# A change to a kernel

A Trainium2 kernel in Tile. Each change is traced through the code before it is run; then its result is given, and at the end why.

## The inputs

From the reference program:

~~~python
D_MODEL = 1024
BATCH = 1
SEQ = 1024
DEPTH = 2
DEC_BATCH = 8
DEC_SEQ = 8
PAST_LEN = 8192
PAGE_SIZE = 128
N_EVEN = (DEPTH + 1) // 2
N_ODD = DEPTH // 2
CONV_W = 4
NORM_EPS = 1e-6
RWKV_HEADS = 8
RWKV_HD = 64
RWKV_W = RWKV_HEADS * RWKV_HD
DECAY_LORA = 64
AAA_LORA = 64
GATE_LORA = 128
RWKV_PROJ = 3 * RWKV_W + DECAY_LORA + AAA_LORA + GATE_LORA
RWKV_GN_EPS = 64e-5
GDN_HEADS = 4
GDN_HD = 128
GDN_W = GDN_HEADS * GDN_HD
GDN_QKV = 3 * GDN_W
GDN_PROJ = GDN_QKV + GDN_W + 2 * GDN_HEADS
GDN_CHUNK = 64
EVEN_PROJ = RWKV_PROJ + GDN_PROJ
MIX_W = RWKV_W + GDN_W
LRU_W = D_MODEL
LRU_HEADS = 8
LRU_BW = LRU_W // LRU_HEADS
LRU_C = 8.0
D_FF = 4 * D_MODEL
kernel_name = 'rwkv7_gdn_rglru_hybrid_step'
_first_inputs = setup_inputs
_narrow_inputs = setup_inputs
~~~

The reference program's inputs, by name, type and shape:

~~~text
x_prompt: float32 [1, 1024, 1024]
x_sample: float32 [8, 8, 1024]
state_rwkv: float32 [1, 8, 8, 64, 64]
state_rwkv_shift: float32 [1, 8, 1792]
state_gdn: float32 [1, 8, 4, 128, 128]
state_gdn_conv: float32 [1, 8, 3, 1536]
state_lru: float32 [1, 8, 1024]
state_lru_conv: float32 [1, 8, 3, 1024]
norm_mix: float32 [2, 1024]
norm_mlp: float32 [2, 1024]
norm_final: float32 [1024]
w_in_even: float32 [1, 1024, 3848]
w_out_even: float32 [1, 1024, 1024]
rwkv_mu: float32 [1, 1792]
rwkv_w0: float32 [1, 512]
rwkv_w2: float32 [1, 64, 512]
rwkv_a0: float32 [1, 512]
rwkv_a2: float32 [1, 64, 512]
rwkv_g2: float32 [1, 128, 512]
rwkv_k_k: float32 [1, 512]
rwkv_k_a: float32 [1, 512]
rwkv_r_k: float32 [1, 8, 64]
rwkv_ln_w: float32 [1, 512]
rwkv_ln_b: float32 [1, 512]
gdn_conv_w: float32 [1, 4, 1536]
gdn_A_log: float32 [1, 4]
gdn_dt_bias: float32 [1, 4]
gdn_norm_w: float32 [1, 128]
w_in_odd: float32 [1, 1024, 2048]
w_out_odd: float32 [1, 1024, 1024]
lru_conv_w: float32 [1, 4, 1024]
lru_conv_b: float32 [1, 1024]
lru_wa: float32 [1, 8, 128, 128]
lru_ba: float32 [1, 8, 128]
lru_wi: float32 [1, 8, 128, 128]
lru_bi: float32 [1, 8, 128]
lru_L: float32 [1, 8, 128]
mlp_up: float32 [2, 1024, 4096]
mlp_down: float32 [2, 4096, 1024]
~~~

## The kernel

This version passes the check below. Parts that the changes do not touch are left out, as marked.

~~~python
import math
from contextlib import ExitStack
from itertools import chain
import numpy as np
import concourse.bass as bass
import concourse.tile as tile
from concourse import mybir
F32 = mybir.dt.float32
F32R = mybir.dt.float32r
AF = mybir.ActivationFunctionType
ALU = mybir.AluOpType
AX = mybir.AxisListType
PSUM = bass.MemoryType.PSUM
DRAM = bass.MemoryType.DRAM
P = 128
# ... lines 16 to 30 left out
def const_layout():
# ... lines 32 to 35 left out
    parts = {
# ... lines 37 to 53 left out
        "sq": (j // 8 == np.arange(8)[None, :]),
# ... lines 55 to 68 left out
MIX = {"in": (14 * P, 1), "sq": (512, 1), "cs": (512, 1), "ee": (520, 1), "av": (512, 1), "kk": (512, 1),
       "bk": (1536, 1), "ga": (1024, 2), "lb": (256, 2), "tb": (256, 2), "rb": (256, 1), "tbtmp": (256, 1),
       "tinv": (512, 3), "qq": (512, 2), "lam": (32, 3), "sg": (P, 3), "ar": (1024, 3), "bonus": (512, 2),
       "uv": (1024, 3), "gr": (1024, 3), "bkt": (1024, 3), "r3": (512, 2), "xg": (512, 2), "s1": (256, 1),
       "yv": (512, 2), "d2": (512, 1), "gS": (512, 2), "gsm": (64, 4),
# ... lines 74 to 79 left out
class Kern:
    def __init__(self, tc, a, o, es, stop=None, dbg=None):
# ... lines 82 to 88 left out
        self.psc = pool("psc", 2, space=PSUM)
# ... lines 90 to 93 left out
        self.dr = pool("dr", space=DRAM)
# ... lines 95 to 100 left out
    def mt(self, tag, n=None):
        c, bufs = MIX[tag]
        bufs = self.more.get(tag, bufs)
        return self.ep.tile([P, c], F32, name=tag, bufs=bufs)[:, :n or c]
# ... lines 105 to 109 left out
    def c(self, k, rows=P):
        o, n = C1000[k]
        return self.ct[:rows, o:o + n] if o < NCONST else self.cg[:rows, o - NCONST:o - NCONST + n]
# ... lines 113 to 117 left out
    def tt(self, out, a, b, op):
        return self.nc.vector.tensor_tensor(out, a, b, op)
    def stt(self, out, a, s, b, op0, op1, **kw):
        return self.nc.vector.scalar_tensor_tensor(out, a, s, b, op0, op1, **kw)
    def mm(self, out, l, r, start=True, stop=True, **kw):
        return self.nc.tensor.matmul(out, l, r, start=start, stop=stop, **kw)
    def tr(self, out, in_, rows=P, base=0):
        return self.nc.tensor.transpose(out, in_, self.c("ident")[base:base + rows, base:base + rows])
    def bank(self, pool=None):
        return (pool or self.psa).tile([P, 512], F32, name="m")
    def setup(self):
        nc, a = self.nc, self.a
        self.et = self.cst.tile([P, 4], F32, name="et")
        for i, e in enumerate((1e-6, 64e-5, 1e-6, 0.0)):
            nc.vector.memset(self.et[:, i:i + 1], e)
        self.ct = self.cst.tile([P, NCONST], F32, name="ct")
        nv = sum(n for _, n in VEC)
        self.vt = self.cst.tile([P, nv + 96], F32, name="vt")
        self.voff = {}
    def setup_vec(self, vp):
        nc, a = self.nc, self.a
        nv = sum(n for _, n in VEC)
# ... lines 140 to 193 left out
    def wload(self, src, kt, f):
        return self.wsplit(self.wraw(src, kt, f), f)
    def wraw(self, src, kt, f):
        out = []
        step = min(kt, max(1, 512 // f))
        for k in range(0, kt, step):
            m = min(step, kt - k)
# ... lines 201 to 249 left out
    def norm(self, h, wname, l):
        xs = self.xtiles()
        self.rs = [None, None]
        for hf, (c0, n, _) in enumerate(HALVES):
            for _ in self.norm_half(hf, lambda f: h[f][:, c0:c0 + n], [x[hf] for x in xs], 8 * l, wname,
                                    self.mid(n), lambda c, m: self.mid(m), ((0, n),)):
                pass
        return xs
    def norm_half(self, hf, h, xs, i, wname, acc, tmp, parts):
        nc = self.nc
        c0, n, chs = HALVES[hf]
        for f in range(8):
# ... lines 262 to 267 left out
            else:
                for o, m in parts:
                    sq = tmp(o, m)
                    self.act(sq, src[:, o:o + m], AF.Square)
                    self.tt(acc[:, o:o + m], acc[:, o:o + m], sq, ALU.add)
            self.stt(lo, src, w, hi.bitcast(F32), ALU.mult, ALU.subtract)
            yield
# ... lines 275 to 285 left out
        for cc, m in chs:
            ps = self.bank()
            o = cc
            while o < cc + m:
# ... lines 290 to 293 left out
                self.mm(ps[:, o - cc:o - cc + k], r[:q, t:t + 1].to_broadcast([q, P]),
# ... lines 295 to 319 left out
    def norm_x(self, xi, h, xs):
# ... lines 321 to 323 left out
        for i, t in enumerate(ts):
# ... lines 325 to 331 left out
        for i, t in enumerate(ts):
# ... lines 333 to 336 left out
        pools = (self.psa, self.psc)
# ... lines 338 to 354 left out
    def ahead(self, f0, f1):
        nc = self.nc
        up = self.a["mlp_up"][0].rearrange("(k p) f -> p k f", p=P)
        for f in range(f0, f1):
            w = self.pre.pop(("up", f), None) or self.wload(up[:, :, f * P:(f + 1) * P], 8, P)
            out = self.mid(TA) if f >= AHEAD[1] else self.mt("fpo", TA)
            for c, m in CH[:2]:
                ps = self.dense(w, 0, P, self.xm, c, m)
                self.relu2(out[:, c:c + m], ps, c, m)
                yield
# ... lines 365 to 405 left out
    def mlp_down(self, l, h, mb):
        down = self.a["mlp_down"][l].rearrange("(k p) f -> p k f", p=P)
        for blk in range(8):
            mids = []
            for j in range(4):
                mh, ml = self.big(F32R), self.big(F32R)
                for c0, n, _ in HALVES:
# ... lines 413 to 422 left out
    def up_fast(self, es, l, h, mb, w_out, ys, xa):
# ... lines 424 to 428 left out
        sp = self.pool(es, "sq")
# ... lines 430 to 432 left out
        ops = [[{} for _ in range(4)] for _ in range(2)]
# ... lines 434 to 443 left out
        def places(half):
            if half == 0:
                for i in range(12):
                    yield [xq.tile([P, 288], F32R, name=f"xe{p}{i}", bufs=1) for p in "hl"]
                for x, y in self.xhalf(self.xpb, TA):
                    for o in (0, 288):
                        yield x[:, o:o + 288], y[:, o:o + 288]
            else:
                for i in chain(range(16, 28), (14, 15), range(14)):
                    x = pair(i)
                    yield x[:, :256], x[:, 256:]
        places = [places(0), places(1)]
        def factors(half):
            for c0, n in pairs[half]:
                acc = self.r(c0, n)
                for f in range(8):
                    src = h[f][:, c0:c0 + n]
                    sq = acc if f == 0 else tmp(n)
                    self.act(sq, src, AF.Square)
                    if f:
                        self.tt(acc, acc, sq, ALU.add)
# ... lines 465 to 475 left out
                for t in range(nt):
                    m = min(P, n - t * P)
                    self.mm(ps[:, t * P:t * P + m], r[:m, t:t + 1].to_broadcast([m, P]), self.c("ident", m)[:, :m])
                self.act(acc, ps[:, :n])
                yield
        def operands(half, ks):
            (a0, n), (b0, _) = pairs[half]
# ... lines 483 to 485 left out
            def part(x, scale=None):
                hi, lo = [t[:, :n] for t in next(places[half])]
# ... lines 488 to 493 left out
            for name in ("B11", "T2", "B21", "T3", "T1", "T4", "B22"):
                for k in ks:
# ... lines 496 to 520 left out
                    yield
        w_out = w_out.rearrange("(k p) f -> p k f", p=P)
        xs = list(zip(xa, xb))
        first = chain(*[operands(0, (k,)) for k in range(4)])
        second = chain(operands(1, (0,)), operands(1, (1,)), operands(1, (2, 3)))
        steps = lambda g, n: [None for _, _ in zip(range(n), g)]
# ... lines 527 to 535 left out
        for hf, (c0, n, chs) in enumerate(HALVES):
            for i, f in enumerate(order):
# ... lines 538 to 548 left out
        fac = chain(factors(0), factors(1))
        def weights(j):
            r11, r12 = self.wraw(up[:, :, 2 * j * P:(2 * j + 1) * P], 8, P)
            r21, r22 = self.wraw(up[:, :, (2 * j + 1) * P:(2 * j + 2) * P], 8, P)
            s1, s2 = [sp.tile([P, 512], F32, name="sw", bufs=2) for _ in range(2)]
            yield self.wsplit([r11], P)
            self.tt(s1, r21, r22, ALU.add)
            self.tt(s2, s1, r11, ALU.subtract)
            yield self.wsplit([s2], P)
            yield self.wsplit([r12], P)
            self.tt(r21, r11, r21, ALU.subtract)
            yield self.wsplit([r21], P)
            self.tt(s2, r12, s2, ALU.subtract)
            yield self.wsplit([s1], P)
            yield self.wsplit([r22], P)
            yield self.wsplit([s2], P)
# ... lines 565 to 570 left out
        def product(j, w, i, half):
            name, b, start = (("B11", "A", 1), ("T2", "B", 1), ("B21", "A", 0), ("T3", "B", 0), ("T1", "C", 1),
                              ("T4", "B", 0), ("B22", "C", 0))[i]
            (a0, n), (b0, _) = pairs[half]
            if start:
                banks[half][b] = self.bank({"A": self.psd, "B": self.psc, "C": self.psa}[b])
            ps = banks[half][b][:, :n]
            for k in range(4):
                (wh, wl), (xh, xl) = w[k], ops[half][k][name]
                for t, (l_, r_) in enumerate(((wh, xh), (wh, xl), (wl, xh))):
# ... lines 581 to 601 left out
        for i, w in enumerate(chain(weights(0), (None, None))):
# ... lines 603 to 612 left out
        for j in range(1, 16):
            for i, w in enumerate(weights(j)):
# ... lines 615 to 653 left out
    def lru(self, h):
        nc, a = self.nc, self.a
        xs = self.norm(h, "norm_mix", 1)
        ys_d = self.dr.tile([P, 8, T], F32, name="yl")
# ... lines 658 to 672 left out
        hh = {}
        def xb(u):
# ... lines 675 to 690 left out
            for c0, n in CHN:
                for g, (t, b) in enumerate(((tr_, "bah"), (ti, "bih"))):
# ... lines 693 to 764 left out
    def final(self, h, t):
# ... lines 766 to 771 left out
        for g, ps in enumerate(pss):
# ... lines 773 to 779 left out
        for g, ps in enumerate(pss):
# ... lines 781 to 785 left out
    def scratch(self, name, cols, zero):
        t = self.dr.tile([P, cols], F32, name=name)
# ... lines 788 to 790 left out
    def blockinv(self, nb, lb, put, get):
# ... lines 792 to 795 left out
        with self.tc.high_priority(PRI):
            for j in range(15):
                r = 15 - j
                tv = tmp[:nb, :r * (j + 1)].rearrange("p (i k) -> p i k", k=j + 1)
                self.tt(tv, lb[:nb, j, j + 1:16, None].to_broadcast([nb, r, j + 1]),
                        tb[:nb, j:j + 1, 0:j + 1].to_broadcast([nb, r, j + 1]), ALU.mult)
                self.tt(tb[:nb, j + 1:16, 0:j + 1], tb[:nb, j + 1:16, 0:j + 1], tv, ALU.subtract)
            nc.vector.tensor_copy(rb[:nb], tb[:nb].rearrange("p i k -> p k i"))
        put(1, tb)
        put(2, rb)
# ... lines 806 to 809 left out
    def tick(self, n=1):
        self.credit += n * self.rate
        while self.credit >= 1:
            self.credit -= 1
            next(self.fill, None)
    def drain(self):
        for _ in self.fill:
            pass
    def even(self):
        nc, a = self.nc, self.a
        self.win = a["w_in_even"][0].rearrange("(k p) f -> p k f", p=P)
        self.gd = self.dr.tile([P, 12, T], F32, name="gd")
        self.gz = self.dr.tile([P, 4, T], F32, name="gz")
        self.gb = self.dr.tile([8, T], F32, name="gb")
        self.rd = [self.dr.tile([P, 14, n], F32, name=f"rd{h}") for h, (_, n, _) in enumerate(HALVES)]
        self.rn = [self.dr.tile([8, n], F32, name=f"rn{h}") for h, (_, n, _) in enumerate(HALVES)]
        self.yg = self.dr.tile([P, 4, T], F32, name="yg")
        self.yr = self.dr.tile([P, 4, T], F32, name="yr")
        self.hp = self.dr.tile([P, 8, T], F32, name="hp")
        self.ma = self.dr.tile([P, AHEAD[2], TA], F32, name="ma")
# ... lines 830 to 844 left out
        with es, self.tc.tile_pool(name="xin", bufs=1, reuse_waits="tile") as xi, \
                self.tc.tile_pool(name="ph1", bufs=1, reuse_waits="tile") as p1:
# ... lines 847 to 849 left out
            self.load_x(xi)
            self.norm_x(xi, 0, xa)
            self.setup_vec(xi)
            for i, k in enumerate(("gdn_A_log", "gdn_dt_bias")):
                src = a[k]
                nc.sync.dma_start(self.ht[:, i, :], bass.AP(tensor=src.tensor, offset=src.offset, ap=[[0, P], [1, 4]]))
            self.rows_in(self.shl, a["state_rwkv_shift"].rearrange("a s d -> (a s) d"), 14, 8)
            g = self.shifted(0)
            for _ in range(6):
                next(g)
            self.norm_x(xi, 1, xb)
            for _ in g:
                pass
            self.gdn_bg()
            nc.gpsimd.dma_start(self.cg, a["consts"][:, NCONST:])
            self.rows_in(self.cvl, a["state_gdn_conv"].rearrange("a s j d -> (a s j) d"), 12, 24)
            for g in (self.delta_in(0), self.delta_z(0)):
                for _ in g:
                    pass
            z = p1.tile([P, 576], F32, name="z")
            nc.gpsimd.memset(z, 0.0)
            self.rscr = [[self.scratch(f"rs{i}{j}", 520, z if j else None) for j in range(3)] for i in range(3)]
            self.gscr = [[self.scratch(f"gs{i}{j}", 516, z if j else None) for j in range(3)] for i in range(2)]
        with self.tc.tile_pool(name="mix", bufs=1, reuse_waits="tile") as ep:
            self.ep, self.more = ep, {}
            W = self.rwkv_start()
            G = self.gdn_start(self.gdn_rates(sp))
            self.credit = 0
            self.fill, self.rate = self.shifted(1), SHIFT_RATE
            for stage in ORDER:
                if stage == "d":
                    self.drain()
                    self.rows_out(self.sho, 14, 9, [(0, 1, self.o["rwkv_shift_p"][0]),
                                                    (1, 9, self.o["rwkv_shift_s"][0])])
                    self.fill, self.rate = self.delta_in(1), DELTA_RATE
                elif stage == "z":
                    self.drain()
                    self.rows_out(self.cvo, 12, 27, [(0, 3, self.o["gdn_conv_p"][0, 0]),
                                                     (3, 27, self.o["gdn_conv_s"][0].rearrange("s j d -> (s j) d"))])
                    self.fill, self.rate = self.delta_z(1), Z_RATE
                elif stage == "o":
                    self.drain()
                    self.fill, self.rate = self.out_half(0), OUT_RATE
                elif stage == "u":
                    self.drain()
                    self.fill, self.rate = chain(self.up_start(), self.ahead(0, AHEAD[0])), UP_RATE
                elif stage[0] == "r":
                    self.rwkv(int(stage[1]), W)
# ... lines 898 to 906 stand in the diff
                                               [:, :, f * P:(f + 1) * P], 8, P)
        keep.close()
    def up_start(self):
        xs = self.xhalf(self.xpb, TA)
        self.rs = [None, None]
        for f, (_, lo) in enumerate(xs):
            self.nc.sync.dma_start(lo.bitcast(F32), self.hp[:, f, :TA])
        yield from self.norm_half(0, lambda f: xs[f][1].bitcast(F32), xs, 0, "norm_mlp", self.mt("fth", TA),
                                  lambda o, m: self.mt("fpp", m), CH[:2])
        self.xm = [(x, x) for x in xs]
    def shifted(self, h):
        nc = self.nc
        c0, n, chs = HALVES[h]
        ss = self.mt("fth", n)[:8]
        todo = []
        for t in self.order:
            pp = self.mt("fpp")
            px = None if h else self.mt("fps").rearrange("p (s t) -> p s t", s=8)[:, :, :9]
            out = self.mt("fpo", n)
            if h == 0:
                nc.gpsimd.memset(pp[:, 0:1], 0.0)
                nc.gpsimd.tensor_copy(px[:, :, 0], self.shl[:, t, :])
            else:
                nc.gpsimd.tensor_copy(pp[:, 0:1], self.edge[:, t:t + 1])
            w = self.pre.pop(t * P, None) or self.wload(self.win[:, :, t * P:(t + 1) * P], 8, P)
            for c, m in chs:
                self.evac(pp, px, 1, self.dense(w, 0, P, self.xs, c, m), c, m, c0, c0 + 512)
                while todo:
                    todo.pop(0)()
                    if t == 12 and not todo:
                        self.act(ss, ss, AF.Sqrt, bias=self.et[:8, 0:1])
                        nc.vector.reciprocal(ss, ss)
                        nc.sync.dma_start(self.rn[h], ss)
                if c < chs[-1][0]:
                    yield
            segs = [(out[:, :512], pp[:, 1:513], pp[:, :512])]
            if h == 0:
                nc.gpsimd.tensor_copy(self.edge[:, t:t + 1], pp[:, 512:513])
                nc.gpsimd.tensor_copy(self.sho[:, t, 1:9], px[:, :, 8])
                segs.append((out[:, 512:].rearrange("p (s t) -> p s t", t=8), px[:, :, 1:9], px[:, :, 0:8]))
            else:
                nc.gpsimd.tensor_copy(self.sho[:, t, 0:1], pp[:, 512:513])
            for dst, cur, prev in segs:
                self.act(dst, cur, AF.Copy, scale=self.v("omu", t))
                self.stt(dst, prev, self.v("rwkv_mu", t), dst, ALU.mult, ALU.add)
            nc.sync.dma_start(self.rd[h][:, t, :], out)
            if 4 <= t < 8:
                todo += [self.head_squares(t, c - c0, m, ss, out[:, c - c0:c - c0 + m]) for c, m in chs]
            yield
    def head_squares(self, t, o, m, ss, x):
        sq = self.mt("fpp", m)
        self.act(sq, x, AF.Square, scale=self.v("rwkv_k_k", t - 4))
        def add():
            ps = self.bank(self.psd)
            self.mm(ps[:8, :m], self.c("heads")[:, 8 * (t - 4):8 * (t - 3)], sq)
# ... lines 962 to 978 left out
    def delta_in(self, h):
# ... lines 980 to 983 left out
        for slot, t in enumerate((4, 5, 6, 7, 0, 1, 2, 3, 8, 9, 10, 11)):
# ... lines 985 to 993 left out
            for c, m in chs:
                self.evac(pp, px, 3, self.dense(w, 0, P, self.xs, c, m), c, m, c0, c0 + 512)
                if c < chs[-1][0]:
                    yield
# ... lines 998 to 1005 left out
            yield
    def delta_z(self, h):
        nc = self.nc
        c0, n, chs = HALVES[h]
        for hd in range(4):
            w = self.wload(self.win[:, :, (26 + hd) * P:(27 + hd) * P], 8, P)
            out = self.mt("fpo", n)
            for c, m in chs:
                self.act(out[:, c - c0:c - c0 + m], self.dense(w, 0, P, self.xs, c, m), AF.Copy, scale=0.5)
                if c < chs[-1][0]:
                    yield
            self.silu(out)
            nc.sync.dma_start(self.gz[:, hd, c0:c0 + n], out)
            yield
    def out_half(self, h):
# ... lines 1021 to 1024 left out
        else:
            xs = [self.ep.tile([P, 1024], F32R, name="xo", tag=t, bufs=MIX[t][1]) for t in ("ar", "uv", "gr", "bkt") * 2]
# ... lines 1027 to 1033 left out
        for f in range(8):
# ... lines 1035 to 1042 left out
            for c, m in chs:
# ... lines 1044 to 1049 left out
                if c < chs[-1][0]:
                    yield
            nc.sync.dma_start(self.hp[:, f, c0:c0 + n], xe)
            yield
    def gdn_rates(self, sp):
# ... lines 1055 to 1060 left out
        for bs, (c0, n, _) in zip(((0, 1, 2, 3, 8), (4, 5, 6, 7)), HALVES):
# ... lines 1062 to 1075 left out
        self.tt(tmp, bt[:, :, 4:8], ht[:, 1:2, :].to_broadcast([P, 9, 4]), ALU.add)
        self.softplus(flat(gg), flat(tmp), 36)
        self.stt(gg, gg, -1.0, ht[:, 0:1, :].to_broadcast([P, 9, 4]), ALU.mult, ALU.mult)
# ... lines 1079 to 1093 left out
        self.tt(gms, gg[:64, 8, :, None].to_broadcast([64, 4, 8]),
                self.c("sq", 64)[:, None, :].to_broadcast([64, 4, 8]), ALU.mult)
        ps = self.bank()
        self.mm(ps[:, :32], self.c("ones", 64), gms.rearrange("p h s -> p (h s)"))
        egs = sp.tile([P, 4, 8], F32, name="egs", bufs=1)
        self.act(egs, ps[:, :32].rearrange("p (h s) -> p h s", s=8), AF.Exp)
        nc.vector.tensor_scalar(negc, egc, -1.0, None, op0=ALU.mult)
        return dict(beta=beta, gg=gg, gc=gc, egc=egc, edl=edl, egl=egl, egs=egs, negc=negc)
# ... lines 1102 to 1106 left out
    def gdn(self, b, X):
        R = self.gdn_block(X["n"], b, X)
# ... lines 1109 to 1118 left out
    def gdn_block(self, n, b, X):
# ... lines 1120 to 1123 left out
        G = self.mt("ar", 8 * m).rearrange("p (a t) -> p a t", a=8)
        nc.sync.dma_start(G, self.gd[:, 0:8, c0:c0 + m])
        V = self.mt("sq", 4 * m).rearrange("p (a t) -> p a t", a=4)
# ... lines 1127 to 1129 left out
        kv = self.mt("uv")
        kt, vk = h4(kv[:, :512]), h4(kv[:, 512:])
# ... lines 1132 to 1134 left out
        nq = self.mt("bkt")
        nt, o1 = h4(nq[:, :512]), h4(nq[:, 512:])
        qr = self.mt("gr")
        qk, r3 = h4(qr[:, :512]), h4(qr[:, 512:])
        for i in range(2):
            p = self.bank()
            for hd in range(4):
                self.tr(p[:m, hd * P:(hd + 1) * P], G[:, 4 * i + hd, :])
            if i == 0:
                self.act(kt[:m], h4(p[:m]))
# ... lines 1145 to 1153 left out
        for hd in range(4):
            self.tr(pv[:m, hd * P:(hd + 1) * P], V[:, hd, :])
        self.tt(vk[:m], h4(pv[:m]), iq[:m, 0:4, None].to_broadcast([m, 4, P]), ALU.mult)
        dd = h4(self.mt("cs"))
        pg = self.bank()
        for hd in range(4):
            self.mm(pg[:m, hd * m:(hd + 1) * m], X["gg"][:m, b, hd:hd + 1].to_broadcast([m, m]),
                    self.c("uts" if samp else "ut", m)[:, :m])
        for hd in range(4):
# ... lines 1163 to 1165 left out
        for i in range(2):
            gv = self.bank()[:m, :4 * m].rearrange("p (h a i) -> p h a i", h=2, a=2)
            for h in range(2):
                hd = 2 * i + h
                self.mm(gv[:, h], G[:, hd, :], G[:, hd:hd + 5:4, :])
# ... lines 1171 to 1185 left out
        def put(i, src):
            nc.sync.dma_start(scr[i](0, blocks), src[:nb])
# ... lines 1188 to 1191 left out
        t, r = self.blockinv(nb, lb, put, get)
# ... lines 1193 to 1195 left out
        else:
# ... lines 1197 to 1201 left out
            for lev, mk in enumerate(("g1", "g2", "g3")):
                q = h4(self.mt("qq"))
                self.tt(q, prod(nt, t), self.c(mk)[:, None, :].to_broadcast([P, 4, P]), ALU.mult)
# ... lines 1205 to 1209 left out
        return dict(m=m, c0=c0, G=G, kt=kt, vk=vk, rq=rq, w=w, qk=qk, r=r, o1=o1, v1=nt, sm=sm)
    def gdn_mid(self, b, R, X, p1, p2):
        nc = self.nc
        m, w = R["m"], R["w"]
        h4 = lambda x: x.rearrange("p (h d) -> p h d", h=4)
        bc = lambda x: x[:, :, None].to_broadcast([m, 4, P])
        x = h4(self.mt("d2"))
        for hd in range(4):
            self.stt(x[:m, hd], p1[:m, hd * P:(hd + 1) * P], X["negc"][:m, b, hd:hd + 1], R["vk"][:m, hd],
                     ALU.mult, ALU.add)
        o1, v1 = R["o1"], R["v1"]
        for hd in range(4):
            self.act(o1[:m, hd], p2[:m, hd * P:(hd + 1) * P], AF.Copy, scale=X["egc"][:m, b, hd:hd + 1])
        pu = self.bank(self.psc)
        for hd in range(4):
            self.mm(pu[:m, hd * P:(hd + 1) * P], R["r"][:m, hd, :m], x[:m, hd])
        self.tt(x[:m], h4(pu[:m]), bc(w[:m, 1]), ALU.mult)
        for hd in range(4):
            self.act(v1[:m, hd], pu[:m, hd * P:(hd + 1) * P], AF.Copy, scale=w[:m, 0, hd:hd + 1])
        return x
    def gdn_chain(self, b, R, X, S):
        nc = self.nc
        G = R["G"]
        p1, p2 = self.bank(self.psc), self.bank(self.psc)
        for hd in range(4):
            self.mm(p1[:, hd * P:(hd + 1) * P], G[:, hd, :], S[:, hd, :])
        for hd in range(4):
            self.mm(p2[:, hd * P:(hd + 1) * P], G[:, 4 + hd, :], S[:, hd, :])
        sn = self.mt("gS").rearrange("p (h d) -> p h d", h=4)
        for hd in range(4):
            self.act(sn[:, hd], S[:, hd], AF.Copy, scale=X["egl"][:, b, hd:hd + 1])
        v2 = self.gdn_mid(b, R, X, p1, p2)
        p3 = self.bank(self.psc)
        for hd in range(4):
            self.mm(p3[:, hd * P:(hd + 1) * P], R["kt"][:, hd, :], v2[:, hd, :])
        self.tt(sn, sn, p3.rearrange("p (h d) -> p h d", h=4), ALU.add)
        return sn
    def gdn_sample(self, R, X):
        nc, a = self.nc, self.a
        G, m = R["G"], R["m"]
        sts = []
        for hd, tag in enumerate(("ar", "uv", "gr", "bkt")):
            sts.append(self.mt(tag).rearrange("p (s v) -> p s v", s=8))
            nc.gpsimd.dma_start(sts[hd], a["state_gdn"][0, :, hd].rearrange("s k v -> k s v"))
        p1, p2 = self.bank(self.psc), self.bank(self.psc)
        for hd in range(4):
            fv = self.bank(self.psp)[:, :P].rearrange("p (a t) -> p a t", a=2)
            for s in range(8):
                self.mm(fv[:, :, s * 8:(s + 1) * 8], sts[hd][:, s, :], G[:, hd:hd + 5:4, s * 8:(s + 1) * 8])
            fs = self.mt("s1", 128).rearrange("p (a t) -> p a t", a=2)
            nc.vector.tensor_copy(fs, fv)
# ... lines 1261 to 1277 stand in the diff
        h4 = lambda x: x.rearrange("p (h d) -> p h d", h=4)
        p4 = self.bank(self.psp)
        for hd in range(4):
            self.mm(p4[:m, hd * P:(hd + 1) * P], R["qk"][:m, hd, :m], R["v1"][:m, hd])
        ot = R["o1"]
        Z = self.mt("yv", 4 * m).rearrange("p (a t) -> p a t", a=4)
        nc.sync.dma_start(Z, self.gz[:, :, R["c0"]:R["c0"] + m])
        self.tt(ot[:m], ot[:m], h4(p4[:m]), ALU.add)
        so = R["sm"][:, 32:36]
        for hd in range(4):
            self.act(p4[:m, hd * P:(hd + 1) * P], ot[:m, hd], AF.Square, accum_out=so[:m, hd:hd + 1])
        sc = P ** -0.5
        f = R["sm"][:m, 40:48].rearrange("p (a h) -> p a h", a=2)
        rq = R["rq"][:m, 4:8]
        self.tt(f[:, 0], rq, rq, ALU.mult)
        self.tt(f[:, 0], f[:, 0], so[:m], ALU.mult)
        self.act(f[:, 0], f[:, 0], AF.Sqrt, bias=self.et[:m, 0:1], scale=sc * sc / P)
        nc.vector.reciprocal(f[:, 0], f[:, 0])
        self.stt(f[:, 1], f[:, 0], sc, rq, ALU.mult, ALU.mult)
        self.tt(ot[:m], ot[:m], f[:, 1, :, None].to_broadcast([m, 4, P]), ALU.mult)
        ps = self.bank(self.psp)
        for hd in range(4):
            self.tr(ps[:, hd * m:(hd + 1) * m], ot[:m, hd, :], rows=m)
        self.stt(Z, ps[:, :4 * m].rearrange("p (a t) -> p a t", a=4), self.v("gdn_norm_w"), Z, ALU.mult, ALU.mult)
        nc.sync.dma_start(self.yg[:, :, R["c0"]:R["c0"] + m], Z)
    def rwkv_start(self):
        nc, a, sp = self.nc, self.a, self.sp
        X = {"n": 0}
        X["wa2"] = sp.tile([P, 512], F32, name="wa2")
        nc.gpsimd.dma_start(X["wa2"][:64], a["rwkv_w2"][0])
        nc.gpsimd.dma_start(X["wa2"][64:], a["rwkv_a2"][0])
        X["g2"] = sp.tile([P, 512], F32, name="g2")
        nc.gpsimd.dma_start(X["g2"], a["rwkv_g2"][0])
        X["scan"] = sp.tile([P, 768], mybir.dt.bfloat16, name="scan")
        for o, n, k, w in ((0, 512, "scan", 64), (512, 256, "scans", 8)):
            nc.vector.tensor_copy(X["scan"][:, o:o + n].rearrange("p (a b) -> p a b", b=w),
                                  self.c(k)[:, None, :].to_broadcast([P, n // w, w]))
        X["st"] = sp.tile([P, 4, 64], F32, name="st", bufs=3)
        nc.gpsimd.memset(X["st"], 0.0)
        return X
    def rwkv(self, b, X):
        nc = self.nc
        R = self.rwkv_block(X["n"], b, X)
        X["n"] += 1
        if b < 8:
            y, X["st"] = self.rwkv_chain(R, X["st"])
        else:
            sts = self.rwkv_states()
# ... lines 1326 to 1332 stand in the diff
                self.tr(ps[:64, p * P:(p + 1) * P], X["st"][:, p, :])
            so = self.mt("d2")[:64]
            nc.vector.tensor_copy(so, ps[:64])
            nc.gpsimd.dma_start(self.o["rwkv_p"][0, 0].rearrange("h v k -> v h k"),
                                so.rearrange("v (h k) -> v h k", k=64))
    def rwkv_block(self, n_, b, X):
        nc = self.nc
        blk = self.c("blk")
        samp = b == 8
        n = 64 if samp else 128
        c0, cpp = COL[b], n // 64
        U, N = 4 * cpp, 4 * n
        S, L = (32, 8) if samp else (U, 64)
        flat = lambda name: self.mt(name, N)
        au = lambda name, **kw: self.mt(name, 2 * N).rearrange("p (u a t) -> p u a t", **kw)
        hu = lambda name: self.mt(name, 2 * N).rearrange("p (h u t) -> p h u t", h=2, t=64)
        v4 = lambda x: x.rearrange("p (a t) -> p a t", a=4)
        v64 = lambda x: x.rearrange("p (u t) -> p u t", t=64)
        f2 = lambda x: x.rearrange("p a t -> p (a t)")
        half = int(c0 >= TA)
        d0 = c0 - TA * half
        rd = self.rd[half]
        rb = self.mt("in", 14 * n).rearrange("p (a t) -> p a t", a=14)
        nc.sync.dma_start(rb, rd[:, :, d0:d0 + n])
        rn = flat("sq")
        for h in range(2):
            src = self.rn[half][h:h + 1, d0:d0 + n]
            stride = self.rn[half].shape[1]
            nc.sync.dma_start(v4(rn[h * 64:h * 64 + 64]), bass.AP(tensor=src.tensor, offset=src.offset,
                                                                  ap=[[0, 64], [2 * stride, 4], [1, n]]))
        xr, xk, xv = f2(rb[:, 0:4]), f2(rb[:, 4:8]), f2(rb[:, 8:12])
        R = dict(n=n, N=N, U=U, cpp=cpp, c0=c0, samp=samp)
        self.act(rb[:64, 12], rb[:64, 12], AF.Tanh)
        sg = self.mt("sg", n)
        self.act(sg, rb[:, 13], AF.Tanh, scale=0.5)
        nc.vector.tensor_scalar(sg, sg, 0.5, 0.5, op0=ALU.mult, op1=ALU.add)
        ps, psr = self.bank(), self.bank()
        for p in range(4):
            for k, m in ((0, 0), (1, 1), (0, 1), (1, 0)):
                f, h64 = p * P + m * 64, slice(k * 64, k * 64 + 64)
                self.mm((ps, psr)[k][m * 64:(m + 1) * 64, p * n:(p + 1) * n], X["wa2"][h64, f:f + 64], rb[h64, 12])
        cs = flat("cs")
        for p in range(4):
            self.act(cs[:, p * n:(p + 1) * n], ps[:, p * n:(p + 1) * n], AF.Tanh, bias=self.v("w0h", p), scale=0.5)
        nc.vector.tensor_scalar(cs, cs, 0.5, 0.5, op0=ALU.mult, op1=ALU.add)
        nc.vector.tensor_tensor_scan(cs, X["scan"][:, 512:] if samp else X["scan"][:, :512], cs, 0.0, ALU.mult, ALU.add)
        e = self.mt("ee", S * (L + 1)).rearrange("p (c t) -> p c t", t=L + 1)
        nc.gpsimd.memset(e[:, :, 0:1], 1.0)
        sv = lambda x: x.rearrange("p (c t) -> p c t", t=L)
        self.act(e[:, :, 1:], sv(cs), AF.Exp, scale=-EMH)
        self.act(cs, cs, AF.Exp, scale=EMH)
        lam = self.mt("lam", S)
        nc.gpsimd.tensor_copy(lam, e[:, :, L])
# ... lines 1386 to 1392 left out
        kf = flat("sq")
# ... lines 1394 to 1399 left out
        ar = au("ar", a=2, t=64)
        bk = self.mt("bk", 3 * N).rearrange("p (u a t) -> p u a t", a=3, t=64)
        self.stt(bk[:, :, 0, :], v64(av), 0.5, v64(cs), ALU.mult, ALU.mult)
        self.tt(bk[:, :, 1, :], v64(kf), v64(cs), ALU.mult)
# ... lines 1404 to 1409 left out
        self.tt(sub(ar[:, :, 0, :]), s4(sv(kk)), s4(e[:, :, 0:L]), ALU.mult)
        self.tt(sub(ar[:, :, 1, :]), s4(sv(xr)), s4(e[:, :, 1:]), ALU.mult)
        self.tick()
        sq = flat("sq")
        for p in range(4):
            q = slice(p * n, (p + 1) * n)
            self.stt(sq[:, q], xr[:, q], self.v("rwkv_r_k", p), kf[:, q], ALU.mult, ALU.mult)
        ps = self.bank()[:, :N]
        self.mm(ps, blk, sq)
        bonus = flat("bonus")
        self.tt(bonus, ps, xv, ALU.mult)
        uv = au("uv", a=2, t=64)
        uvp = uv.rearrange("p (a c) h t -> p a c h t", a=4)
# ... lines 1423 to 1429 left out
        for hh, q, qo in HR:
            self.act(uv[qo, :, hh, :], v64(ps[qo, :N]))
        self.tick()
        ga = hu("ga")
        gr = hu("gr")
        mask = self.c("mgs" if samp else "mg").rearrange("p (a t) -> p a t", a=2)
        for u0 in range(0, U, 4):
            gp = [self.bank(), self.bank()]
            for u in range(u0, u0 + 4):
                for hh, k in ((0, 0), (1, 1), (0, 1), (1, 0)):
                    r = slice(hh * 64, hh * 64 + 64)
                    self.mm(gp[hh][k * 64:(k + 1) * 64, (u - u0) * P:(u - u0 + 1) * P], bk[r, u, hh + k, :],
                            ar[r, u].rearrange("p a t -> p (a t)"))
            for j, g in enumerate((ga, gr)):
                for hh in range(2):
                    gv = gp[hh].rearrange("p (u a t) -> p u a t", a=2, t=64)
                    self.tt(g[:, hh, u0:u0 + 4], gv[:, :, j, :], mask[:, j:j + 1, :].to_broadcast([P, 4, 64]),
                            ALU.mult)
        xg = flat("xg")
        ps = self.bank()
        for u in range(U):
            for hh, q, qo in HR:
                self.mm(ps[q, u * 64:(u + 1) * 64], ga[qo, hh, u, :], uv[qo, u, hh, :])
        self.act(xg, ps[:, :N])
        bkt = hu("bkt")
        for hh, q, qo in HR:
            ps = self.bank()
            for u in range(U):
                nc.tensor.transpose(ps[:, u * 64:(u + 1) * 64],
                                    bk[q, u, hh:hh + 2, :].rearrange("p a t -> p (a t)"), self.c("ident")[q, q])
            self.act(bkt[:, hh], v64(ps[:, :N]))
        self.tick()
        scr = self.rscr[n_ % 2]
        nb = 8 * U
        rows = [[64, 64], [4160, U], [1, 64]]
        blocks = [[1040, nb], [64, 16], [1, 16]]
        for hh in range(2):
            nc.sync.dma_start(scr[0](hh * U * 4160, rows), ga[hh * 64:hh * 64 + 64, hh])
        lb = self.mt("lb").rearrange("p (j i) -> p j i", j=16)
        nc.sync.dma_start(lb[:nb], scr[0](0, blocks))
        def put(k, src):
            nc.sync.dma_start(scr[k](0, blocks), src[:nb])
        def get(k):
            t = v64(flat("tinv"))
            for hh in range(2):
                nc.sync.dma_start(t[hh * 64:hh * 64 + 64], scr[k](hh * U * 4160, rows))
            return t
        t, r = self.blockinv(nb, lb, put, get)
        if samp:
            r3 = v64(flat("r3"))
            nc.gpsimd.tensor_copy(r3, r)
            r = r3
        else:
            def prod(lf, rf):
                ps = self.bank(self.psb)
                for u in range(8):
                    for hh, q, qo in HR:
                        self.mm(ps[q, u * 64:(u + 1) * 64], lf(q, hh, u), rf[q, u, :])
                return v64(ps)
            for lev, mk in enumerate(("q1", "q2")):
                q_ = v64(flat("qq"))
                self.tt(q_, prod(lambda q, hh, u: ga[q, hh, u, :], t),
                        self.c(mk)[:, None, :].to_broadcast([P, 8, 64]), ALU.mult)
                if lev < 1:
                    self.tt(t, t, prod(lambda q, hh, u: r[q, u, :], q_), ALU.subtract)
                r2 = r if lev < 1 else v64(flat("r3"))
# ... lines 1496 to 1502 stand in the diff
        v4 = lambda x: x.rearrange("p (a t) -> p a t", a=4)
        xs = R["xg"][:, :, c]
        self.tt(xs, xs, state, ALU.add)
        up = self.bank(self.psc)
        for p in range(4):
            for hh in range(2):
                q = slice(hh * 64, hh * 64 + 64)
                self.mm(up[q, p * 64:(p + 1) * 64], R["r"][q, p * cpp + c, :], xs[q, p, :])
        self.act(uv[0:64, :, c, 0, :], v4(up[0:64, :256]), AF.Copy, scale=-1.0)
        self.nc.vector.tensor_scalar(uv[64:, :, c, 1, :], v4(up[64:, :256]), -1.0, None, op0=ALU.mult)
    def rwkv_chain(self, R, st):
        ar, uv, gr, bkt = R["ar"], R["uv"], R["gr"], R["bkt"]
        PH = [(p, hh, slice(hh * 64, hh * 64 + 64)) for p in range(4) for hh in range(2)]
        yp = self.bank(self.psp)
        for c in range(2):
            xp = self.bank(self.psc)
            for p, hh, q in PH:
                self.mm(xp[q, p * 64:(p + 1) * 64], ar[q, 2 * p + c, 0, :], st[q, p, :])
            self.rwkv_solve(R, c, xp[:, :256].rearrange("p (a t) -> p a t", a=4))
            sp = self.bank(self.psc)
            for p, hh, q in PH:
                self.mm(sp[q, p * 64:(p + 1) * 64], bkt[:, hh, 2 * p + c, :], uv[:, p, c, hh, :])
            s1 = self.mt("s1").rearrange("p (a t) -> p a t", a=4)
            self.tt(s1, sp[:, :256].rearrange("p (a t) -> p a t", a=4), st, ALU.add)
            sn = self.sp.tile([P, 4, 64], F32, name="st", bufs=3)
            lc = R["lam"].rearrange("p (a c) -> p a c", c=2)[:, :, c:c + 1]
            self.tt(sn, s1, lc.to_broadcast([P, 4, 64]), ALU.mult)
            cols = lambda p: slice((2 * p + c) * 64, (2 * p + c + 1) * 64)
            for p, hh, q in PH:
                self.mm(yp[q, cols(p)], st[q, p, :], ar[q, 2 * p + c, 1, :], start=(c == 0 and p == 0), stop=False,
                        skip_group_check=True)
            for p, hh, q in PH:
                self.mm(yp[q, cols(p)], uv[:, p, c, hh, :], gr[:, hh, 2 * p + c, :], start=False,
                        skip_group_check=True)
            st = sn
            self.tick()
        y = self.mt("yv")
        self.act(y, yp)
        return y, st
    def rwkv_states(self):
        nc, a = self.nc, self.a
        sts = []
        for p in range(4):
            if p % 2 == 0:
                s2 = self.mt(("uv", "bkt")[p // 2]).rearrange("p (a s v) -> p a s v", a=2, s=8)
            st = s2[:, p % 2]
            ps = self.bank(self.psp)
            for s0 in (0, 4):
                sin = self.mt("yv")[:64].rearrange("p (s f) -> p s f", f=P)
                for hh in range(2):
                    nc.sync.dma_start(sin[:, :, hh * 64:(hh + 1) * 64],
                                        a["state_rwkv"][0, s0:s0 + 4, 2 * p + hh].rearrange("s v k -> v s k"))
                for s in range(4):
                    self.tr(ps[:, (s0 + s) * 64:(s0 + s + 1) * 64], sin[:, s, :], rows=64)
            nc.vector.tensor_copy(st, ps.rearrange("p (s v) -> p s v", v=64))
            sts.append(st)
        return sts
    def rwkv_sample(self, R, sts):
        ar, uv, gr = R["ar"], R["uv"], R["gr"]
        HR = [(hh, slice(hh * 64, hh * 64 + 64)) for hh in range(2)]
        fs = self.mt("d2").rearrange("p (c a t) -> p c a t", c=4, a=2)
        fv = self.bank(self.psc).rearrange("p (c a t) -> p c a t", c=4, a=2)
        for p in range(4):
            for hh, q in HR:
                for s in range(8):
                    self.mm(fv[q, p, :, s * 8:(s + 1) * 8], sts[p][q, s, :], ar[q, p, :, s * 8:(s + 1) * 8])
        self.act(fs, fv)
        xp = self.bank(self.psc)
        for p in range(4):
            for hh, q in HR:
                self.mm(xp[q, p * 64:(p + 1) * 64], fs[q, p, 0, :], self.c("ident")[q, q])
        self.rwkv_solve(R, 0, xp[:, :256].rearrange("p (a t) -> p a t", a=4))
        yp = self.bank(self.psp)
        for p in range(4):
            for hh, q in HR:
                self.mm(yp[q, p * 64:(p + 1) * 64], uv[:, p, 0, hh, :], gr[:, hh, p, :])
        y = self.mt("yv", 256)
# ... lines 1580 to 1600 stand in the diff
                for s in range(4):
                    self.tr(ps[:64, s * P:(s + 1) * P], st[:, s0 + s, :])
                nc.vector.tensor_copy(sout, ps[:64].rearrange("p (s f) -> p s f", f=P))
# ... lines 1604 to 1609 stand in the diff
        blk = self.c("blk")
        ps = self.bank(self.psp)[:, :N]
        self.mm(ps, blk, y)
        self.stt(y, ps, -1.0 / 64, y, ALU.mult, ALU.add)
        d2 = self.mt("d2", N)
        self.act(d2, y, AF.Square)
        ps = self.bank(self.psp)
        for p in range(4):
            self.mm(ps[:8, :n], self.c("heads")[:, 8 * p:8 * p + 8], d2[:, p * n:(p + 1) * n], start=(p == 0),
                    stop=(p == 3))
        rs = d2[:8, :n]
        self.act(rs, ps[:8, :n], AF.Sqrt, bias=self.et[:8, 1:2], scale=1.0 / 64)
        nc.vector.reciprocal(rs, rs)
        ps = self.bank(self.psp)
        for p in range(4):
            self.mm(ps[:, p * n:(p + 1) * n], self.c("headst", 8)[:, p * P:(p + 1) * P], rs)
        self.tt(y, y, ps[:, :N], ALU.mult)
        for p in range(4):
            q = slice(p * n, (p + 1) * n)
            self.act(y[:, q], y[:, q], AF.Identity, bias=self.v("rwkv_ln_b", p), scale=self.v("rwkv_ln_w", p))
        self.tt(y, y, R["bonus"], ALU.add)
        ps = self.bank(self.psp)
        for p in range(4):
            self.mm(ps[:, p * n:(p + 1) * n], X["g2"][:, p * P:(p + 1) * P], R["sg"])
        self.tt(y, y, ps[:, :N], ALU.mult)
        nc.gpsimd.dma_start(self.yr[:, :, c0:c0 + n], y.rearrange("p (a t) -> p a t", a=4))
        self.tick()
def body(tc, a, o, stop=None, dbg=None):
    with ExitStack() as es:
        K = Kern(tc, a, o, es, stop, dbg)
        K.setup()
        K.even()
        K.wpools(es, 4 - WBUF[0], 4 - WBUF[1])
        hp = K.pool(es, "h0")
        h = [hp.tile([P, T], F32, name=f"h{f}") for f in range(8)]
        main = ExitStack()
        K.xp = K.pool(main, "xp")
        K.wk = K.pool(main, "wk")
        K.dp = (K.psd, K.psc)
        for _ in K.ahead(*AHEAD[1:]):
            pass
        xb = K.xhalf(K.xp, T - TA)
        for c0, n, _ in HALVES[::-1]:
            for f in range(8):
                tc.nc.sync.dma_start(h[f][:, c0:c0 + n], K.hp[:, f, c0:c0 + n])
        for _ in K.norm_half(1, lambda f: h[f][:, TA:], xb, 0, "norm_mlp", K.mid(512), lambda c, m: K.mid(m),
                             ((0, 512),)):
            pass
# ... lines 1658 to 1660 left out
        mb = K.dr.tile([P, 32, T], F32, name="mb")
# ... lines 1662 to 1665 left out
_INS = ["x_prompt", "x_sample", "state_rwkv", "state_rwkv_shift", "state_gdn", "state_gdn_conv", "state_lru",
# ... lines 1667 to 1670 left out
_OUTS = [("y_prompt", (1, 1024, 1024)), ("y_sample", (8, 8, 1024)), ("rwkv_p", (1, 1, 8, 64, 64)),
         ("rwkv_s", (1, 8, 8, 64, 64)), ("rwkv_shift_p", (1, 1, 1792)), ("rwkv_shift_s", (1, 8, 1792)),
         ("gdn_p", (1, 1, 4, 128, 128)), ("gdn_s", (1, 8, 4, 128, 128)), ("gdn_conv_p", (1, 1, 3, 1536)),
         ("gdn_conv_s", (1, 8, 3, 1536)), ("lru_p", (1, 1, 1024)), ("lru_s", (1, 8, 1024)),
         ("lru_conv_p", (1, 1, 3, 1024)), ("lru_conv_s", (1, 8, 3, 1024))]
def kernel(**inputs):
# ... lines 1677 to 1687 left out
    return tuple(r.results[0]["out_" + k] for k, _ in _OUTS)
~~~

## The check

Each version is built for the chip and then run in the instruction-level simulator with its race detector on. The run must end, and the outputs must be finite and agree with the reference within bounds. A version can fail by a data race, a semaphore race, a deadlock, NaN or inf, wrong values, a read of memory that it has not written, or a refusal by the build. The simulator fills memory that was never written with NaN and refuses most reads of bytes that still belong to an earlier tile. Tile gives a tile its slot at its first write; tiles of one tag take their slots in the order in which the code first writes them, while other ready work may be reordered; a deadlock over slots is found when the kernel is built.

## Change 1, to the kernel above

~~~diff
--- before.py
+++ after.py
@@ -898,9 +898,12 @@
                 else:
                     self.gdn(int(stage[1]), G)
             self.drain()
+            late = chain(self.rwkv_update(), self.gdn_update(G))
             for g in (self.out_half(1), self.ahead(AHEAD[0], AHEAD[1])):
                 for _ in g:
-                    pass
+                    next(late, None)
+            for _ in late:
+                pass
             f = AHEAD[1]
             if f < AHEAD[2]:
                 self.pre["up", f] = self.wload(a["mlp_up"][0].rearrange("(k p) f -> p k f", p=P)
@@ -1261,17 +1264,9 @@
             self.tr(p1[:m, hd * P:(hd + 1) * P], fs[:, 0, :])
             self.tr(p2[:m, hd * P:(hd + 1) * P], fs[:, 1, :])
         v2 = self.gdn_mid(8, R, X, p1, p2)
-        for hd in range(4):
-            for s0 in (0, 4):
-                st = sts[hd][:, s0:s0 + 4]
-                v2m = self.mt("yv")[:64].rearrange("p (s v) -> p s v", s=4)
-                self.tt(v2m, v2[:64, hd:hd + 1, :].to_broadcast([64, 4, P]),
-                        self.c("sq", 64)[:, s0:s0 + 4, None].to_broadcast([64, 4, P]), ALU.mult)
-                self.tt(st, st, X["egs"][:, hd, s0:s0 + 4, None].to_broadcast([P, 4, P]), ALU.mult)
-                p3 = self.bank(self.psc)
-                self.mm(p3, R["kt"][:64, hd, :], v2m.rearrange("p s v -> p (s v)"))
-                self.tt(st, st, p3.rearrange("p (s v) -> p s v", v=P), ALU.add)
-                nc.gpsimd.dma_start(self.o["gdn_s"][0, s0:s0 + 4, hd].rearrange("s k v -> k s v"), st)
+        self.late_g = self.dr.tile([64, 2, 4, P], F32, name="lateg")
+        for i, x in enumerate((v2, R["kt"])):
+            nc.gpsimd.dma_start(self.late_g[:, i], x[:64])
     def gdn_post(self, b, R, X):
         nc = self.nc
         m = R["m"]
@@ -1326,7 +1321,13 @@
             y = self.rwkv_sample(R, sts)
         self.rwkv_post(R, y, X)
         if b == 8:
-            self.rwkv_update(R, sts)
+            self.late_r = self.dr.tile([P, 4096], F32, name="later")
+            put = lambda i, n, x: self.nc.gpsimd.dma_start(self.late_r[:, i * 512:i * 512 + n], x)
+            put(0, 512, R["uvt"])
+            put(1, 512, R["bkt"].rearrange("p h u t -> p (h u t)"))
+            put(2, 32, R["lam"])
+            for p in range(4):
+                put(4 + p, 512, sts[p].rearrange("p s v -> p (s v)"))
         if b == 7:
             ps = self.bank(self.psp)
             for p in range(4):
@@ -1496,7 +1497,7 @@
                 self.tt(r2, r, prod(lambda q, hh, u: q_[q, u, :], r), ALU.subtract)
                 r = r2
         self.tick()
-        R.update(xg=xg.rearrange("p (a c t) -> p a c t", a=4, t=64), lam=lam, ar=ar, bonus=bonus, uv=uvp, ga=ga, gr=gr, bkt=bkt, r=r, sg=sg)
+        R.update(uvt=uv.rearrange("p u a t -> p (u a t)"), xg=xg.rearrange("p (a c t) -> p a c t", a=4, t=64), lam=lam, ar=ar, bonus=bonus, uv=uvp, ga=ga, gr=gr, bkt=bkt, r=r, sg=sg)
         return R
     def rwkv_solve(self, R, c, state):
         uv, cpp = R["uv"], R["cpp"]
@@ -1580,21 +1581,30 @@
         self.tt(y.rearrange("p (a t) -> p a t", a=4), yp[:, :256].rearrange("p (a t) -> p a t", a=4), fs[:, :, 1, :],
                 ALU.add)
         return y
-    def rwkv_update(self, R, sts):
-        nc = self.nc
-        uv, bkt = R["uv"], R["bkt"]
+    def rwkv_update(self):
+        nc = self.nc
+        ub = self.mt("in", 1024).rearrange("p (i h u t) -> p i h u t", i=2, h=2, t=64)
+        lam = self.mt("sg", 32)
+        nc.gpsimd.dma_start(ub.rearrange("p i h u t -> p (i h u t)"), self.late_r[:, :1024])
+        nc.gpsimd.dma_start(lam, self.late_r[:, 1024:1056])
+        uv = ub[:, 0].rearrange("p h u t -> p (h u t)").rearrange("p (u h t) -> p u h t", h=2, t=64)
+        bkt = ub[:, 1]
         HR = [(hh, slice(hh * 64, hh * 64 + 64)) for hh in range(2)]
         for p in range(4):
-            st = sts[p]
+            st = self.mt("ga", 512)
+            nc.gpsimd.dma_start(st, self.late_r[:, 2048 + p * 512:2560 + p * 512])
+            st = st.rearrange("p (s v) -> p s v", s=8)
+            yield
             sp = self.bank(self.psc)
             for hh, q in HR:
                 uvm = self.mt("d2").rearrange("p (s v) -> p s v", v=64)
-                self.tt(uvm, uv[:, p, 0, hh:hh + 1, :].to_broadcast([P, 8, 64]),
+                self.tt(uvm, uv[:, p, hh:hh + 1, :].to_broadcast([P, 8, 64]),
                         self.c("sq")[:, :, None].to_broadcast([P, 8, 64]), ALU.mult)
                 self.mm(sp[q, :], bkt[:, hh, p, :], uvm.rearrange("p s v -> p (s v)"))
             self.tt(st, st, sp.rearrange("p (s v) -> p s v", v=64), ALU.add)
-            lm = R["lam"][:, p * 8:(p + 1) * 8, None]
+            lm = lam[:, p * 8:(p + 1) * 8, None]
             self.tt(st, st, lm.to_broadcast([P, 8, 64]), ALU.mult)
+            yield
             for s0 in (0, 4):
                 sout = self.mt("yv")[:64].rearrange("p (s f) -> p s f", f=P)
                 ps = self.bank(self.psp)
@@ -1604,6 +1614,26 @@
                 for hh in range(2):
                     nc.gpsimd.dma_start(self.o["rwkv_s"][0, s0:s0 + 4, 2 * p + hh].rearrange("s v k -> v s k"),
                                         sout[:, :, hh * 64:(hh + 1) * 64])
+    def gdn_update(self, X):
+        nc = self.nc
+        v2 = self.mt("cs")[:64].rearrange("p (h v) -> p h v", v=P)
+        kt = self.mt("sq")[:64].rearrange("p (h k) -> p h k", k=P)
+        for i, x in enumerate((v2, kt)):
+            nc.gpsimd.dma_start(x, self.late_g[:, i])
+        for hd in range(4):
+            sts = self.mt("ga").rearrange("p (s v) -> p s v", s=8)
+            nc.gpsimd.dma_start(sts, self.a["state_gdn"][0, :, hd].rearrange("s k v -> k s v"))
+            yield
+            for s0 in (0, 4):
+                st = sts[:, s0:s0 + 4]
+                v2m = self.mt("yv")[:64].rearrange("p (s v) -> p s v", s=4)
+                self.tt(v2m, v2[:, hd:hd + 1, :].to_broadcast([64, 4, P]),
+                        self.c("sq", 64)[:, s0:s0 + 4, None].to_broadcast([64, 4, P]), ALU.mult)
+                self.tt(st, st, X["egs"][:, hd, s0:s0 + 4, None].to_broadcast([P, 4, P]), ALU.mult)
+                p3 = self.bank(self.psc)
+                self.mm(p3, kt[:, hd, :], v2m.rearrange("p s v -> p (s v)"))
+                self.tt(st, st, p3.rearrange("p (s v) -> p s v", v=P), ALU.add)
+                nc.gpsimd.dma_start(self.o["gdn_s"][0, s0:s0 + 4, hd].rearrange("s k v -> k s v"), st)
     def rwkv_post(self, R, y, X):
         nc = self.nc
         n, N, c0 = R["n"], R["N"], R["c0"]
~~~

### Trace

1. Hunks in order.
 - `even`: after the last `self.drain()` a chain `late` of two generators is stepped once per yield of `out_half(1)` and `ahead(...)`, then run out.
 - `gdn_sample`: the state update goes; DRAM tile `lateg` [64,2,4,128] receives `v2` and `R["kt"]`.
 - `rwkv`, b == 8: the update call goes; DRAM tile `later` [128,4096] receives uv, bkt, lam and four states.
 - `rwkv_block`: `R` gains `uvt`, a flat view of `uv`.
 - `rwkv_update`: becomes a generator; tags `in`, `sg`, `ga`, `d2`, `yv`; pools psc, psp.
 - `gdn_update`: new; tags `cs`, `sq`, `ga`, `yv`; pool psc.

2. Column map of `later`. `put = lambda i, n, x: ... self.late_r[:, i * 512:i * 512 + n]`. For i=0: 0..511 is uv; i=1: 512..1023 is bkt; i=2 with n=32: 1024..1055 is lam; i=4..7: 2048..4095 are the states. The reads are `[:, :1024]`, `[:, 1024:1056]` and `2048 + p * 512:2560 + p * 512`: p=0 gives 2048..2559, p=3 gives 3584..4095. Every column read has a writer. Columns 1056..2047 are never written and never read, so no NaN comes from there.

3. Are the sources 512 wide, and is the index order kept? At b=8, n=64, cpp=1, U=4, N=256. `au("uv")` is `mt("uv", 512)` as (u=4, a=2, t=64); `hu("bkt")` is 512 as (h=2, u=4, t=64). Reload: `mt("in", 1024)` with i=2, h=2, t=64 leaves u=4. The flattened `ub[:, 0]` is reshaped `p (u h t) -> p u h t`, u=4. The old read `uv[:, p, 0, hh:hh + 1, :]` used `p (a c) h t` with a=4, c=1, so u equals p. The new `uv[:, p, hh:hh + 1, :]` names the same elements. `bkt[:, hh, p, :]` keeps h, u, t order. Both agree.

4. Are uv, bkt, lam and the states final and fully written when saved? `uv[qo, :, hh, :]` is filled in the block, and `rwkv_solve` writes `uv[0:64, :, c, 0, :]` and `uv[64:, :, c, 1, :]` at c=0. Between `qo` and these solve writes, both partition halves of each head are meant to be filled, and the old update already took all 128 partitions as its matmul operand. The saves follow `rwkv_sample` and `rwkv_post`, exactly where the update stood. `rwkv_post` writes `y`, `d2`, PSUM and, by a DMA, `self.yr`, none of these. `lam` is `gpsimd.tensor_copy(lam, e[:, :, L])` with S=32. The states come from `tensor_copy(st, ps...)` for p=0..3, all [128,8,64]. Saved values equal the old inputs.

5. Do the states survive that long? s2 tiles sit in `uv` and `bkt`, three buffers each, beside R's own. The old update held them to the same point; now the save DMAs are the last readers. Lifetimes do not grow.

6. GDN side. `gdn_mid` returns `x = h4(self.mt("d2"))`, rows :m with m=64 written: last by `self.tt(x[:m], h4(pu[:m]), ...)`. `kt` is written at `kt[:m]`. `x[:64]` is [64,4,128] and `late_g[:, i]` is [64,4,128]. `gdn_update` reloads into `mt("cs")[:64]` and `mt("sq")[:64]`, 512 columns as 4 × 128. The matmul `kt[:, hd, :]` [64,128] against v2m [64,512] gives [128,512], one 2 KiB bank.

7. Initial GDN states are reloaded from `state_gdn` rather than saved. Had `gdn_sample` changed `sts` before the old update? It only used `sts[hd][:, s, :]` as a matmul operand, so the input is still the right base. The removed loop was the only writer of `gdn_s` for s0 in 0,4 and hd in 0..3; the new loop writes the same eight slices. `X["egs"]` is a bufs=1 tile from `sp`, written over all 128 partitions by `self.act(egs, ...)`. `G` is the object passed to `self.gdn(..., G)`; whether `gdn` forwards it unchanged is left out, but the old `gdn_sample(R, X)` read `X["egs"]`.

8. Are `late_r` and `late_g` attributes set before use? The generators run no body until the first `next(late, None)`, inside the first trip of `out_half(1)`, after the ORDER loop. The stage "r8" and its gdn counterpart must have run by then, since only they produce the sample outputs.

9. Ordering through DRAM: saves are DMAs on the gpsimd queue and so are the reloads. The Trainium skill (DMA page) states that two DMAs on one queue are not ordered and that the completion semaphore must be waited for. Both ends are tiles of `self.dr`, and the automatic dependency tracking covers a tile's write and later read, so that wait is generated. So this closes.

10. Slots, walked. Long-lived tiles: `ub` in `in` (1 buffer), `lam` in `sg` (3), then `cs` and `sq` (1 each). Within `rwkv_update`, `in` and `sg` are taken once. `ga` (2) is taken at p=0,1,2,3 and then hd=0..3; each is last read before the next is written in code order. `d2` (1): hh=0 is read by its matmul before hh=1 is written; `yv` (2) rotates the same way. `gdn_update` takes `cs` and `sq` after `rwkv_update` ends.

11. Could interleaved code ask for a held single-buffer tag? While `ub` is held across yields, a second `in` tile in `out_half(1)` or `ahead` would wait on reads that come later in code and could deadlock. `ahead` takes `fpo`, and weights through `wload`. `out_half` takes `ar`, `uv`, `gr`, `bkt` in its printed branch; its remaining lines are left out. The printed lines show no `in`, `sg`, `cs`, `sq` or `ga` there. No cycle is shown.

12. PSUM. `sp` is allocated after the first yield of each trip and drained by `self.tt(st, st, sp...)` before the second. `ps` in psp is drained by `tensor_copy(sout, ...)`, and `p3` is drained before any yield. Thus no bank of the new code is held over a yield. The two matmuls into `sp[q, :]` write partitions 0..63 and 64..127, disjoint quadrants, each start=True; per the Trainium skill (PSUM page), `first_mm` clears only the quadrants written.

13. Neighbours and space. On Vector, the multiply by `lm` follows the add on the same tile, ordered by tracking. The SBUF tags all existed at full width (`mt` always makes `[P, c]`), so no bytes are added. DMAs touch SBUF and DRAM only, with equal F32 dtypes and no transpose of partitions on the SBUF side. Exhaustion: `for _ in late: pass` finishes the remainder, inside the `mix` pool that holds `self.ep`.

14. Weighing. No index, lifetime or ordering fault appears. The riskiest new access is the reload of `late_r[:, :1024]` into the single `in` slot held across yields: its data is closed by the six-part column map of step 2, and its slot by `ahead` taking only `fpo` and by the printed `out_half` tags. The residue is a clash in the omitted `out_half` lines. The forecast is a pass.

Verdict before the run: it passes the check (chance of passing: 79 in 100).

### Result

The version passed the check. It also gave the right result on a Trainium2 chip.

## Why change 1 passed

A near version produced NaN or inf:

~~~text
NonfiniteError: later_6352 has 65536 nan elements, 100%
~~~

From that version to this one:

~~~diff
--- before.py
+++ after.py
@@ -1322,12 +1322,11 @@
         self.rwkv_post(R, y, X)
         if b == 8:
-            self.late_r = self.dr.tile([P, 5 * 1024], F32, name="later")
+            self.late_r = self.dr.tile([P, 4096], F32, name="later")
             put = lambda i, n, x: self.nc.gpsimd.dma_start(self.late_r[:, i * 512:i * 512 + n], x)
             put(0, 512, R["uvt"])
             put(1, 512, R["bkt"].rearrange("p h u t -> p (h u t)"))
             put(2, 32, R["lam"])
-            for p in (0, 2):
-                put(4 + 2 * p, 512, sts[p].rearrange("p s v -> p (s v)"))
-                put(5 + 2 * p, 512, sts[p + 1].rearrange("p s v -> p (s v)"))
+            for p in range(4):
+                put(4 + p, 512, sts[p].rearrange("p s v -> p (s v)"))
         if b == 7:
             ps = self.bank(self.psp)
~~~

The change moves the sample-state update past the ORDER loop by parking its operands in DRAM, so it holds only if every column read back was written under the same offset. The easiest place to break is the state part of `later`. The reader takes `self.late_r[:, 2048 + p * 512:2560 + p * 512]` for p = 0..3, which is columns 2048 to 4095. `put(4 + p, 512, ...)` in `for p in range(4)` writes exactly 2048, 2560, 3072 and 3584 onward, and 4096 columns are enough.

The near version doubled an index that already stepped by two: `for p in (0, 2)` with `4 + 2 * p` and `5 + 2 * p` gives slots 4, 5, 8 and 9. These are columns 2048 to 3071 and 4096 to 5119. They fit its 5120 columns, so no bound is broken, but 3072 to 4095 stay unwritten while the reader asks for them at p = 2 and p = 3.

The message fits: 65536 is 128 × 512, one whole state read, all NaN. It is likely the p = 2 read; the message does not say which. The rule is the check's own: memory never written holds NaN. The unwritten columns 1056 to 2047 in the passing version are harmless because no read covers them.

The trace in hindsight. Step 2 decided it: it paired each column read with a `put`, which is the pairing the near version broke. One false count: step 14 says "six-part column map", but step 2 lists seven writes (three, then four states); six is the number of reads. Steps 8 and 11 rested on left-out lines: ORDER, and the rest of `out_half`. The passing run settles for this version that the saves precede the reloads and that no slot clash with the omitted `out_half` lines deadlocks.

To carry over. When a change parks tiles in a DRAM scratch and reloads them later, evaluate the writer's and the reader's offset formulas for every trip and confirm that each column read is written; a scratch that is large enough does not show this.
